# A change to a kernel

A Trainium2 kernel in raw Bass. Each change is traced through the code before it is run; then its result is given, and at the end why.

## The inputs

From the reference program:

~~~python
D_MODEL = 1024
BATCH = 1
SEQ = 512
DEPTH = 1
ATTN_WIDTH = D_MODEL // 2
POOL_WIDTH = D_MODEL - ATTN_WIDTH
DIFF_HEADS = 4
DIFF_HEAD_DIM = ATTN_WIDTH // DIFF_HEADS
DIFF_QK_DIM = DIFF_HEAD_DIM // 2
ROT_DIM = DIFF_QK_DIM // 4
ROPE_THETA = 500000.0
POOL_WINDOWS = (2, 4, 8, 16)
POOL_GROUPS = len(POOL_WINDOWS)
POOL_GROUP_DIM = POOL_WIDTH // POOL_GROUPS
IN_WIDTH = 3 * ATTN_WIDTH + POOL_WIDTH
N_EXPERTS = 32
TOP_K = 4
D_FF = D_MODEL
SWIGLU_ALPHA = 1.702
SWIGLU_LIMIT = 7.0
Q_BLOCK = 128
MOE_BLOCK = 128
EPS = 1e-5
kernel_name = "hymba_diffattn_pool_moe_block"
_drawn_inputs = setup_inputs
def setup_inputs(seed: int = 0) -> dict:
    key = jax.random.key(seed)
    ks = jax.random.split(key, 20)
    f32 = jnp.float32
    L = DEPTH
    nrm = lambda k, shape, s: jax.random.normal(k, shape, f32) * s
    x = jax.random.normal(ks[0], (BATCH, SEQ, D_MODEL), f32)
    start = jax.random.randint(ks[1], (BATCH, 1), 0, 4096, dtype=jnp.int32)
    positions = start + jnp.arange(SEQ, dtype=jnp.int32)[None, :]
    return {
        "x": x,
        "positions": positions,
        "attn_norm_w": 1.0 + nrm(ks[2], (L, D_MODEL), 0.02),
        "w_in": nrm(ks[3], (L, D_MODEL, IN_WIDTH), D_MODEL ** -0.5),
        "lambda_q1": nrm(ks[4], (L, DIFF_QK_DIM), 0.1),
        "lambda_k1": nrm(ks[5], (L, DIFF_QK_DIM), 0.1),
        "lambda_q2": nrm(ks[6], (L, DIFF_QK_DIM), 0.1),
        "lambda_k2": nrm(ks[7], (L, DIFF_QK_DIM), 0.1),
        "subln_w": 1.0 + nrm(ks[8], (L, DIFF_HEAD_DIM), 0.02),
        "pool_w": nrm(ks[9], (L, POOL_GROUPS, POOL_GROUP_DIM, POOL_GROUP_DIM), POOL_GROUP_DIM ** -0.5),
        "pool_scale": 1.0 + nrm(ks[10], (L, POOL_WIDTH), 0.02),
        "w_out": nrm(ks[11], (L, D_MODEL, D_MODEL), D_MODEL ** -0.5),
        "ffn_norm_w": 1.0 + nrm(ks[12], (L, D_MODEL), 0.02),
        "router_w": nrm(ks[13], (L, D_MODEL, N_EXPERTS), D_MODEL ** -0.5),
        "router_b": nrm(ks[14], (L, N_EXPERTS), 0.01),
        "w_gate_up": nrm(ks[15], (L, N_EXPERTS, D_MODEL, 2 * D_FF), D_MODEL ** -0.5),
        "b_gate_up": nrm(ks[16], (L, N_EXPERTS, 2 * D_FF), 0.01),
        "w_down": nrm(ks[17], (L, N_EXPERTS, D_FF, D_MODEL), D_FF ** -0.5),
        "b_down": nrm(ks[18], (L, N_EXPERTS, D_MODEL), 0.01),
        "final_norm_w": 1.0 + nrm(ks[19], (D_MODEL,), 0.02),
    }
def setup_inputs(seed=0):
    import zlib
    import numpy as np
    out = dict(_drawn_inputs(seed))
    spreads = {}
    factors = {'b_gate_up': 8.0, 'b_down': 8.0, 'final_norm_w': 2.829}
    for name, (base, spread) in spreads.items():
        noise = np.random.default_rng([zlib.crc32(name.encode()), seed]).standard_normal(out[name].shape)
        drawn = base * np.exp(spread * noise) if base else spread * noise
        out[name] = __import__('jax').numpy.asarray(drawn.astype(out[name].dtype))
    for name, factor in factors.items():
        out[name] = (out[name] * factor).astype(out[name].dtype)
    return out
~~~

## The kernel

This version passes the check below. Parts that the changes do not touch are left out, as marked.

~~~python
import concourse.bass as bass
from concourse import mybir
from contextlib import ExitStack
import math
import numpy as np
F32 = mybir.dt.float32
BF16 = mybir.dt.bfloat16
I32 = mybir.dt.int32
U32 = mybir.dt.uint32
ALU = mybir.AluOpType
ACT = mybir.ActivationFunctionType
AX = mybir.AxisListType.X
P = 128
S = 512
D = 1024
TT = S // P
KT = D // P
HEADS = 4
QKD = 64
ROT = 16
WINDOWS = (2, 4, 8, 16)
O_BANK = (5, 5, 4, 5)
POOL_ORDER = (3, 2, 1, 0)
NE = 32
TOPK = 4
F = D
FT = F // P
BLK = 128
HB = 32
HALF = BLK // 2
NB = 4
SUB = F // NB
MAX_EXTRA = 15
LAM_INIT = 0.8 - 0.6 * math.exp(0.0)
SCALE = QKD ** -0.5
EPS = 1e-5
ALPHA = 1.702
LIMIT = 7.0
THETA = 500000.0
NEG = -1.0e30
OUT_OF_TOKENS = 1024
OUT_OF_ROWS = 4096
# ... lines 43 to 46 left out
ROUND = 12582912.0
PI_SAFE = 3.1415925
AHEAD = 3
LOOP_DVE = 2 * 8
EXTRA_DVE = 9
Q_AT = NE + 2 + MAX_EXTRA
D_AT = Q_AT + NE + 1
class Count:
    def __init__(self, eng, sem):
        self.eng, self.sem, self.n, self.off = eng, sem, 0, None
    def tick(self, ins):
        ins.then_inc(self.sem, 1)
        self.n += 1
        return self
    def settle(self):
        if self.off is None:
            self.eng.wait_ge(self.sem, self.n)
        else:
            self.eng.wait_ge(self.sem, self.off + self.n)
def hybrid_block(nc, x, positions, attn_norm_w, w_in, lambda_q1, lambda_k1, lambda_q2, lambda_k2,
# ... lines 67 to 69 left out
    with ctx:
        def sb(name, shape, dt=F32):
            return ctx.enter_context(nc.sbuf_tensor(name, shape, dt))
        def sem(name):
            return ctx.enter_context(nc.semaphore(name))
        gu_slot = [sb("gu_slot_a", [P, KT, 2 * F]), sb("gu_slot_b", [P, KT, 2 * F])]
# ... lines 76 to 80 left out
        before = sb("before", [P, P], BF16)
        ones_h = sb("ones_h", [P, P], BF16)
        iota_n = sb("iota_n", [P, BLK])
# ... lines 84 to 90 left out
        counts_i = sb("counts_i", [1, D_AT + (NB - 1) * (NE + 1)], I32)
        slot_a = gu_slot[0][:, :, :].rearrange("p a b -> p (a b)")
        slot_b = gu_slot[1][:, :, :].rearrange("p a b -> p (a b)")
        def part(flat, at, *dims):
            n = int(np.prod(dims))
            v = flat[:, at:at + n]
            if len(dims) == 1:
                return v
            names = "abcd"[:len(dims)]
            return v.rearrange("p (%s) -> p %s" % (" ".join(names), " ".join(names)),
                               **dict(zip(names, dims)))
        h_t = part(slot_a, 0, KT, S)
        qk_tok = part(slot_a, 4096, 2, TT, 512)
        qk_t = part(slot_a, 8192, 2, HEADS, S)
        v_sb = part(slot_a, 12288, TT, 512)
        u_t = part(slot_a, 14336, TT, S)
        probs = part(slot_a, 4096, 2, 2, 512)
        mix = part(slot_a, 6144, 2, 512)
        mix_t = part(slot_a, 7168, 2, 512)
        xn1_sb = part(slot_a, 14336, 2, D)
        w_in_sb = gu_slot[1]
        w_out_sb = dn_slot
        sh = shared[:, :]
        x_sb = part(sh, 0, TT, D)
        cat_t = part(sh, 4096, KT, S)
        o_sb = part(sh, 8192, 2, HEADS, P)
        pool_tmp = gu_slot[1][:, KT - 1, 0:S]
        pool_w_sb = gu_slot[1][:, KT - 1, S:2 * S].rearrange("p (g c) -> p g c", g=4)
        pool_d = cat_t[:, 4:8, :]
        bias_rows = shared[0:3 * NE, 4096:4096 + 3 * F]
        xn_sb = part(sh, 8192, D)
        xg = part(sh, 0, D)
        xe_t = part(sh, 1024, 2, KT, BLK)
        spread = part(sh, 3072, 256).bitcast(BF16).rearrange("p (b r n) -> p b r n", b=NB, r=NB)
        bias_sel = part(sh, 3328, 32)[0:3 * NE, :].bitcast(BF16).rearrange("p (s n) -> p s n", s=2)
        y_rows = [part(sh, at, SUB) for at in (3392, 3648, 8016, 8272)]
        g_t = part(sh, 3904, 2, SUB)
        s_t = part(sh, 4416, 2, SUB)
# ... lines 129 to 146 left out
        count_f = part(sh, 7324, NE)
        over = part(sh, 7356, NE)
        over_sum = part(sh, 7388, NE)
        zero32 = part(sh, 7420, NE)
# ... lines 151 to 154 left out
        more = part(sh, 8784, NB - 1, NE)
        more_sum = part(sh, 8880, NB - 1, NE)
        q_f = part(sh, 8976, NE)
        q_total = part(sh, 9008, 1)
# ... lines 159 to 162 left out
        neg_lam = sm[:, 8:9]
# ... lines 164 to 189 left out
        AN, FN, PS, SL, POS = 0, 8, 16, 20, 32
        lam_in = part(sh, 7424, 256)[0:1, :].rearrange("p (a b c) -> p a b c", a=2, b=2)
        lam_pr = part(sh, 7680, 128)[0:1, :].rearrange("p (a c) -> p a c", a=2)
        lam_s = part(sh, 7808, 8)[0:1, :]
        ones_f = part(sh, 7824, P)[0:1, :]
# ... lines 195 to 203 left out
        ps = ctx.enter_context(nc.psum_tensor("ps", [P, 8, 512], F32))
        def x2h(i):
            return x_sb[:, i, :].rearrange("p (j t) -> p j t", j=KT)
        def bank4(b):
            return ps[:, b, :].rearrange("p (a c) -> p a c", a=4)
        def turned_act(b):
            return ps[:, 2 + b % 2, SUB * (b // 2):SUB * (b // 2) + SUB].rearrange("p (a t) -> p a t", a=2)
        x2_dram = nc.dram_tensor("x2_dram", [S, D], F32).ap()
        xn_dram = nc.dram_tensor("xn_dram", [S, D], F32).ap()
        ys_dram = nc.dram_tensor("ys_dram", [TOPK * S, D], F32).ap()
        x_tiles = x[0].rearrange("(i p) d -> i p d", p=P)
# ... lines 215 to 223 left out
        s_x = [sem(f"x_loaded{i}") for i in range(TT)]
        s_win = [sem(f"w_in_loaded{i}") for i in range(4)]
        s_wout = sem("w_out_loaded")
        s_small = sem("small_loaded")
        s_lam_in = sem("lambda_loaded")
# ... lines 229 to 233 left out
        dve_seq = sem("dve_seq")
# ... lines 235 to 239 left out
        vec_ready = sem("vectors_ready")
        lam_exp = sem("lambda_exp")
        lam_sum = sem("lambda_sum")
        lam_bc = sem("lambda_spread")
# ... lines 244 to 255 left out
        qkt_ready = sem("qk_t_ready")
# ... lines 257 to 260 left out
        scored = sem("scored")
# ... lines 262 to 323 left out
        moe_sum = sem("moe_summed")
        sumsq3 = sem("sumsq_final")
        rstd3_done = sem("rstd_final_done")
        out_ready = sem("out_tile_ready")
        out_stored = sem("out_stored")
        slot_free = sem("slot_free")
        ys_sb = part(slot_a, 0, TT, TOPK, D)
        x2_sb = part(slot_b, 0, TT, D)
        fnw_sb = part(slot_b, 4096, D)
        sq3 = part(slot_b, 5120, D)
        dn_last = part(slot_b, 8192, KT, D)
        block = ctx.enter_context(nc.Block())
        @block.sync
        def _(sp):
            for i in range(TT):
                sp.dma_start(x_sb[:, i, :], x_tiles[i]).then_inc(s_x[i], 16)
                if i == 0:
                    sp.wait_ge(s_small, 16 * 5)
                    sp.wait_ge(s_lam_in, 64)
            for s in range(4):
                sp.dma_start(w_in_sb[:, :, 512 * s:512 * s + 512],
                             w_in_v[:, :, 512 * s:512 * s + 512]).then_inc(s_win[s], 16)
            sp.dma_start(w_out_sb[:, :, :], w_out_v).then_inc(s_wout, 16)
            def load_gu(slot, e, chunks=range(KT), signal=None, n_gu=None, n_dn=None):
                src = w_gu_v[e] if isinstance(e, int) else \
                    w_gu_v[bass.ds(e, 1)].rearrange("a p j c -> (a p) j c")
                for c in chunks:
                    if n_gu is not None:
                        if c < AHEAD:
                            if n_dn is not None:
                                sp.wait_ge(dn_loaded[4 + c - AHEAD], n_dn)
                        else:
                            sp.wait_ge(gu_loaded[slot][c - AHEAD], n_gu + 16)
                    sp.dma_start(gu_slot[slot][:, c, :], src[:, c, :]).then_inc(signal or gu_loaded[slot][c], 16)
            def load_dn(e, signal=None, slot=None, n_gu=None, n_dn=None):
                src = w_dn_v[e] if isinstance(e, int) else \
                    w_dn_v[bass.ds(e, 1)].rearrange("a p j c -> (a p) j c")
                for c in range(4):
                    if n_gu is not None:
                        if c < AHEAD:
                            sp.wait_ge(gu_loaded[slot][KT + c - AHEAD], n_gu + 16)
                        else:
                            sp.wait_ge(dn_loaded[c - AHEAD], n_dn + 16)
                    sp.dma_start(dn_slot[:, 2 * c:2 * c + 2, :],
                                 src[:, 2 * c:2 * c + 2, :]).then_inc(signal or dn_loaded[c], 16)
            sp.wait_ge(u_proj, 4)
            load_gu(1, 0, range(KT - 1), n_gu=0)
            sp.wait_ge(pool_mm, 4)
            load_gu(1, 0, range(KT - 1, KT))
            sp.wait_ge(pv_done, 16)
            sp.wait_ge(o_copied, 16)
            load_gu(0, 1, n_gu=0)
# ... lines 376 to 378 left out
            def blocks_before(e):
                at = Q_AT + e if isinstance(e, int) else e + Q_AT
                return sp.value_load(counts_i[0:1, at:at + 1] if isinstance(e, int) else
                                     counts_i[0:1, bass.ds(at, 1)], min_val=1, max_val=NB * NE)
# ... lines 383 to 420 left out
        def _(pool):
# ... lines 422 to 428 left out
            nc.gpsimd.memset(half_neg, -0.5).then_inc(consts, 1)
            nc.gpsimd.memset(ones_f, 1.0).then_inc(consts, 1)
            seq.settle()
            for t in (ident, ident_h):
# ... lines 433 to 446 left out
            nc.gpsimd.iota(row_id, pattern=[[0, 1]], base=0, channel_multiplier=1,
                           allow_small_or_imprecise_dtypes=True).then_inc(consts, 1)
            nc.gpsimd.iota(iota_n[:, :], pattern=[[1, BLK]], base=0, channel_multiplier=0,
                           allow_small_or_imprecise_dtypes=True).then_inc(consts, 1)
            def rstd(sums, result, exponent, width, signal):
                seq.tick(nc.gpsimd.tensor_scalar(result, sums, 1.0 / width, EPS, ALU.mult, ALU.add))
                seq.settle()
                nc.gpsimd.tensor_tensor(result, result, exponent, ALU.pow).then_inc(signal, 1)
# ... lines 455 to 470 left out
            def o_rstds(i):
                pool.wait_ge(o_copied, 4 * i + 4)
                rstd(ss_o[:, i, :], rstd_o[:, i, :], half_neg[:, 0:4], P, o_rstd)
            pool.wait_ge(turned, 1)
            pool.wait_ge(lam_bc, 1)
            pool.wait_ge(v_proj, 4)
            pool.dma_start(pool_w_sb, pool_w[0].rearrange("g c d -> c g d")).then_inc(s_poolw, 16)
            pool.wait_ge(rows_ready, 3)
            for n, g in enumerate(POOL_ORDER):
# ... lines 480 to 491 left out
                seq.settle()
                nc.gpsimd.tensor_tensor(pool_d[:, g, :], src, u_t[:, g, :], ALU.subtract).then_inc(pooled, 1)
                pool.wait_ge(pooled, n + 1)
                o_rstds(n)
# ... lines 496 to 501 left out
            pool.wait_ge(tables, 1)
            def touch(at, signal=pool_touched):
                return nc.gpsimd.tensor_tensor(sm[:, 185 + at:186 + at], half_neg[:, 0:1], half_neg[:, 0:1],
                                               ALU.add).then_inc(signal, 1)
# ... lines 506 to 508 left out
                def rows_of(n_rows):
                    pool.indirect_dma_start(
                        out=xg[0:n_rows, :], out_offset=None, in_=xn_dram,
                        in_offset=bass.IndirectOffsetOnAxis(ap=idx_src[0:n_rows, b:b + 1], axis=0),
                        bounds_check=S - 1, oob_is_err=False).then_inc(gathered, 16)
# ... lines 514 to 520 left out
            def scatter(s, b, n_rows):
                pool.wait_ge(yr_ready, n_rows)
                touch(b)
                pool.indirect_dma_start(
                    out=ys_quarters, out_offset=bass.IndirectOffsetOnAxis(ap=idx_dst[:, s, b, :], axis=0),
                    in_=y_rows[b], in_offset=None,
                    bounds_check=NB * TOPK * S - 1, oob_is_err=False).then_inc(scattered[b], 16)
# ... lines 528 to 563 left out
        def _(act):
            seq = Count(act, act_seq)
            for at, w, n in ((AN, attn_norm_w, 8), (FN, ffn_norm_w, 8), (PS, pool_scale, 4), (SL, subln_w, 1)):
                act.wait_ge(rows_ready, 1)
                act.dma_start(rows[at:at + n, :], w[0].rearrange("(a b) -> a b", b=P)).then_inc(s_small, 16)
            act.dma_start(rows_i[POS:POS + 4, :], positions[0].rearrange("(a b) -> a b", b=P)).then_inc(s_small, 16)
            for a, (q, k) in enumerate(((lambda_q1, lambda_k1), (lambda_q2, lambda_k2))):
                act.dma_start(lam_in[:, a, 0, :], q).then_inc(s_lam_in, 16)
                act.dma_start(lam_in[:, a, 1, :], k).then_inc(s_lam_in, 16)
            for i in range(TT):
                act.wait_ge(s_x[i], 16)
# ... lines 575 to 581 left out
            act.dma_start(router_bias[:, :], router_b.to_broadcast([P, NE])).then_inc(s_router, 16)
            act.wait_ge(lam_sum, 1)
            nc.scalar.activation(lam_s[:, 2:4], lam_s[:, 0:2], ACT.Exp).then_inc(lam_exp, 1)
            act.wait_ge(ang_ready, 1)
            nc.scalar.activation(ang3, ang, ACT.Sin).then_inc(sincos, 1)
            nc.scalar.activation(ang4, ang2, ACT.Sin).then_inc(sincos, 1)
            def copy_qkt(n):
                s, i = divmod(n, TT)
                act.wait_ge(qk_turned, n + 1)
                nc.scalar.activation(qk_t[:, s, :, P * i:P * i + P], bank4(4 + n % 2), ACT.Copy).then_inc(qkt_ready, 1)
            for n in range(8):
                act.wait_ge(proj, n + 1)
# ... lines 594 to 601 left out
            def take_o(n):
                i, h = divmod(n, HEADS)
                act.wait_ge(pv_done, n + 1)
                if n == 0:
                    act.wait_ge(roped, 8)
                if h == 0 and i >= 2:
                    act.wait_ge(o_turned, i - 1)
                seq.tick(nc.scalar.activation(o_sb[:, i % 2, h, :], ps[:, 6, P * h:P * h + P], ACT.Square,
                                              accum_out=ss_o[:, i, h:h + 1]))
                seq.settle()
                nc.scalar.activation(o_sb[:, i % 2, h, :], ps[:, 6, P * h:P * h + P], ACT.Copy).then_inc(o_copied, 1)
# ... lines 613 to 655 left out
            def sigmoid(b, q):
                act.wait_ge(g_ready, q + 1)
                nc.scalar.activation(s_t[:, b % 2, :], g_t[:, b % 2, :], ACT.Sigmoid, scale=ALPHA).then_inc(sig_ready, 1)
            def gate_rows(s, b, q, n_before):
                act.wait_ge(scattered[b], n_before * 16 + 16)
                act.wait_ge(y_done, q + 2)
                nc.scalar.activation(y_rows[b], ps[:, 4 + b % 2, SUB:2 * SUB], ACT.Copy,
                                     scale=gate_col[:, s, b, :]).then_inc(yr_ready, 1)
# ... lines 664 to 699 left out
        def _(dve):
            V = nc.vector
            seq = Count(dve, dve_seq)
            V.memset(rows, 0.0).then_inc(rows_ready, 1)
            dve.wait_ge(s_small, 16 * 5)
            V.tensor_copy(rows[POS:POS + 4, :], rows_i[POS:POS + 4, :]).then_inc(rows_ready, 1)
            dve.wait_ge(consts, 10)
            seq.tick(V.tensor_scalar(edge, iota_n[:, 0:16], 1.0, None, ALU.add))
            seq.settle()
            V.reciprocal(edge, edge).then_inc(rows_ready, 1)
            dve.wait_ge(s_lam_in, 64)
            seq.tick(V.tensor_tensor(lam_pr, lam_in[:, :, 0, :], lam_in[:, :, 1, :], ALU.mult))
            seq.settle()
            V.reduce_sum(lam_s[:, 0:2], lam_pr, AX).then_inc(lam_sum, 1)
            def norm_x(i):
                dve.wait_ge(rstd_done, i + 1)
                if i >= 2:
                    dve.wait_ge(xn_turned, i - 1)
                V.tensor_scalar(xn1_sb[:, i % 2, :], x_sb[:, i, :], rstd_x[:, i:i + 1], None, ALU.mult).then_inc(xn_ready, 1)
            dve.wait_ge(turned, 1)
            V.tensor_copy(vec_t[:, :], ps[:, 3, 0:36]).then_inc(vec_ready, 1)
            dve.wait_ge(vec_ready, 1)
            norm_x(0)
            for i in range(TT):
                if i + 1 < TT:
                    norm_x(i + 1)
                dve.wait_ge(xn_turned, i + 1)
                for half in range(2):
                    V.tensor_tensor(h_t[:, 4 * half:4 * half + 4, P * i:P * i + P], bank4(4 + half),
                                    vec_t[:, AN + 4 * half:AN + 4 * half + 4, None].to_broadcast([P, 4, P]),
                                    ALU.mult).then_inc(ht_ready, 1)
                if i == 0:
                    dve.wait_ge(lam_exp, 1)
                    seq.tick(V.tensor_tensor(lam_s[:, 4:5], lam_s[:, 3:4], lam_s[:, 2:3], ALU.subtract))
                    seq.settle()
                    V.tensor_scalar(lam_s[:, 5:6], lam_s[:, 4:5], -LAM_INIT, None, ALU.add).then_inc(lam_sum, 1)
            inv_freq = np.float32(THETA) ** (-np.arange(0, ROT, 2, dtype=np.float32) / np.float32(ROT))
            for f in range(ROT // 2):
                seq.tick(V.tensor_scalar(ang[:, :, f], vec_t[:, POS:POS + 4], float(inv_freq[f]), None, ALU.mult))
            seq.settle()
            seq.tick(V.tensor_scalar(ang2, ang, 1.0 / (2 * math.pi), ROUND, ALU.mult, ALU.add))
            seq.settle()
# ... lines 742 to 747 left out
            seq.settle()
            seq.tick(V.tensor_scalar(ang3, ang2, math.pi, -2 * math.pi, ALU.is_gt, ALU.mult))
            seq.settle()
            seq.tick(V.tensor_tensor(ang2, ang2, ang3, ALU.add))
            seq.tick(V.tensor_scalar(ang, ang, PI_SAFE, -PI_SAFE, ALU.min, ALU.max))
            seq.settle()
            V.tensor_scalar(ang2, ang2, PI_SAFE, -PI_SAFE, ALU.min, ALU.max).then_inc(ang_ready, 1)
            dve.wait_ge(sincos, 2)
            seq.tick(V.tensor_copy(cos2[:, :, 0:8], ang4))
            seq.tick(V.tensor_copy(cos2[:, :, 8:16], ang4))
            seq.tick(V.tensor_copy(sin2[:, :, 8:16], ang3))
            seq.tick(V.tensor_scalar(sin2[:, :, 0:8], ang3, -1.0, None, ALU.mult))
            seq.settle()
            dve.wait_ge(lam_bc, 1)
            seq.tick(V.tensor_copy(neg_lam, ps[:, 7, 0:1]))
            for n in range(8):
                s, i = divmod(n, TT)
                dve.wait_ge(proj_copied, n + 1)
                src = ps[:, n % 4, :].rearrange("p (g d) -> p g d", g=8)
                dst = qk_tok[:, s, i, :].rearrange("p (g d) -> p g d", g=8)
                ra, rb = rot_a[:, n % 2], rot_b[:, n % 2]
                co = cos2[:, i, None, :].to_broadcast([P, 8, ROT])
                si = sin2[:, i, None, :].to_broadcast([P, 8, ROT])
                seq.tick(V.tensor_tensor(ra, src[:, :, 0:16], co, ALU.mult))
                seq.tick(V.tensor_tensor(rb[:, :, 0:8], src[:, :, 8:16], si[:, :, 0:8], ALU.mult))
                seq.tick(V.tensor_tensor(rb[:, :, 8:16], src[:, :, 0:8], si[:, :, 8:16], ALU.mult))
                seq.settle()
                V.tensor_tensor(dst[:, :, 0:16], ra, rb, ALU.add).then_inc(roped, 1)
            def evac_mix(n):
                w = P * (n // HEADS + 1)
                dve.wait_ge(mix_turned, n + 1)
                V.tensor_copy(mix_t[:, n % 2, 0:w], ps[:, 4 + n % 2, 0:w]).then_inc(mixt_ready, 1)
            def norm_o(i):
                dve.wait_ge(o_rstd, i + 1)
                V.tensor_tensor(o_sb[:, i % 2], o_sb[:, i % 2], rstd_o[:, i, :, None].to_broadcast([P, HEADS, P]),
                                ALU.mult).then_inc(o_normed, 1)
            def take_cat(i):
                dve.wait_ge(o_turned, i + 1)
                V.tensor_scalar(cat_t[:, 0:4, P * i:P * i + P], bank4(O_BANK[i]), vec_t[:, SL:SL + 1],
                                1.0 - LAM_INIT, ALU.mult, ALU.mult).then_inc(cat_attn, 1)
            for n in range(16):
                b, w = n % 2, P * (n // HEADS + 1)
                if n >= 10 and (n - 10) % 4 == 0:
                    take_cat((n - 10) // 4)
                dve.wait_ge(scored, n + 1)
                seq.tick(V.reduce_max(mx[:, b, :], ps[:, 2 * b:2 * b + 2, 0:w], AX))
                seq.settle()
# ... lines 795 to 801 left out
                seq.settle()
                V.tensor_tensor(coef[:, b, :], rsum[:, b, 1:2], neg_lam, ALU.mult).then_inc(coefed, 1)
                dve.wait_ge(scaled, n + 1)
                V.scalar_tensor_tensor(mix[:, b, 0:w], probs[:, b, 0, 0:w], rsum[:, b, 0:1], probs[:, b, 1, 0:w],
# ... lines 806 to 879 left out
            seq.settle()
            seq.tick(V.tensor_scalar(spot, spot, -1.0, None, ALU.add))
            seq.tick(V.tensor_copy(counts_i[0:1, 0:NE], ps[0:1, 5, 0:NE]))
            seq.tick(V.tensor_copy(count_f, ps[:, 5, 0:NE]))
            seq.tick(V.memset(zero32, 0.0))
            seq.settle()
            for b in range(1, NB):
                seq.tick(V.tensor_scalar(more[:, b - 1], count_f, float(HB * b), None, ALU.is_gt))
            seq.settle()
            for b in range(1, NB):
                seq.tick(V.tensor_tensor_scan(more_sum[:, b - 1], more[:, b - 1], zero32, 0.0, ALU.add, ALU.add))
            seq.settle()
            last = more_sum[0:1, :, NE - 1]
            for b in range(1, NB):
                at = D_AT + (b - 1) * (NE + 1) + NE
                seq.tick(V.tensor_copy(counts_i[0:1, at:at + 1], last[:, b - 1:b]))
            seq.tick(V.reduce_sum(q_total[0:1, :], last, AX))
            seq.settle()
            seq.tick(V.tensor_scalar(counts_i[0:1, Q_AT + NE:Q_AT + NE + 1], q_total[0:1, :], float(NE), None, ALU.add))
            seq.tick(V.tensor_tensor(more_sum, more_sum, more, ALU.subtract))
            seq.settle()
            seq.tick(V.reduce_sum(q_f, more_sum.rearrange("p b e -> p e b"), AX))
            for b in range(1, NB):
                at = D_AT + (b - 1) * (NE + 1)
                seq.tick(V.tensor_copy(counts_i[0:1, at:at + NE], more_sum[0:1, b - 1, :]))
            seq.settle()
            seq.tick(V.tensor_tensor(counts_i[0:1, Q_AT:Q_AT + NE], q_f[0:1, :], iota_n[0:1, 0:NE], ALU.add))
            def select_bias(s, e):
                src = sel3[:, e:e + 1] if isinstance(e, int) else sel3[:, bass.ds(e, 1)]
                seq.tick(V.tensor_copy(bias_sel[:, s, :], src.to_broadcast([3 * NE, HB])))
            def hot(e):
                src = spot[:, :, e:e + 1] if isinstance(e, int) else spot[:, :, bass.ds(e, 1)]
                V.tensor_tensor(one_hot, iota_n[:, None, :].to_broadcast([P, TT, BLK]),
                                src.to_broadcast([P, TT, BLK]), ALU.is_equal).then_inc(hot_ready, 1)
            def take_tokens(s, n):
                dve.wait_ge(idx_sum, n)
                seq.tick(V.tensor_scalar(token_sum, ps[:, 5, 0:1], float(OUT_OF_TOKENS), None, ALU.add))
                seq.settle()
                seq.tick(V.tensor_tensor(token_sum, token_sum, ps[:, 5, 1:2], ALU.add))
                seq.settle()
                V.tensor_copy(idx_src[:, s:s + 1], token_sum).then_inc(idx_ready, 1)
                V.tensor_copy(parts, ps[:, 5, 0:6]).then_inc(parts_ready, 1)
            def take_rows(s, n):
                dve.wait_ge(parts_spread, n)
                blocks = ps[:, 5, 8:8 + 6 * NB].rearrange("p (b c) -> p b c", b=NB)
                seq.tick(V.tensor_copy(tmp_a, blocks[:, :, 2:3]))
                seq.tick(V.tensor_copy(tmp_b, blocks[:, :, 0:1]))
                seq.settle()
                seq.tick(V.tensor_tensor(tmp_a, tmp_a, blocks[:, :, 3:4], ALU.add))
                seq.tick(V.tensor_tensor(tmp_b, tmp_b, blocks[:, :, 1:2], ALU.add))
                seq.settle()
                V.tensor_tensor(gate_col[:, s], tmp_a, blocks[:, :, 4:5], ALU.add).then_inc(gates_taken, 1)
                seq.tick(V.tensor_tensor(tmp_b, tmp_b, blocks[:, :, 5:6], ALU.add))
                seq.settle()
                V.tensor_scalar(idx_dst[:, s], tmp_b, float(NB), quarter_off, ALU.mult, ALU.add).then_inc(dst_taken, 1)
            def take_x(b, n):
                dve.wait_ge(x_turned, n)
                V.tensor_tensor(xe_t[:, b], ps[:, 6:8, :].rearrange("p a (c n) -> p (a c) n", c=4),
                                vec_t[:, FN:FN + 8, None].to_broadcast([P, KT, BLK]), ALU.mult).then_inc(xe_ready, 1)
            def clamp(b, q):
                dve.wait_ge(gu_done, q + 1)
                V.tensor_scalar(g_t[:, b % 2, :], ps[:, b % 2, 0:SUB], LIMIT, None, ALU.min).then_inc(g_ready, 1)
                V.tensor_scalar(u1_t[:, b % 2, :], ps[:, b % 2, SUB:2 * SUB], -LIMIT, LIMIT,
                                ALU.max, ALU.min).then_inc(gu_evac, 1)
            def glu(b, q):
                dve.wait_ge(sig_ready, q + 1)
                V.tensor_tensor(s_t[:, b % 2, :], g_t[:, b % 2, :], s_t[:, b % 2, :], ALU.mult).then_inc(glu_ready, 1)
                dve.wait_ge(gu_evac, q + 2)
                dve.wait_ge(glu_ready, q + 1)
                V.scalar_tensor_tensor(act_sb[:, b % 2, :], u1_t[:, b % 2, :], 1.0, s_t[:, b % 2, :],
                                       ALU.add, ALU.mult).then_inc(act_ready, 1)
            def take_act(b, q):
                dve.wait_ge(act_turned, q + 1)
                V.tensor_copy(act_t[b], turned_act(b)).then_inc(actt_ready, 1)
# ... lines 954 to 958 left out
            for b in range(NB):
                seq.tick(V.tensor_copy(spread[:, b], ident_h[:, None, HB * b:HB * b + HB].to_broadcast([P, NB, HB])))
            seq.settle()
            hot(0)
            take_tokens(0, 1)
            hot(1)
            take_rows(0, 1)
            seq.tick(V.tensor_scalar(over, count_f, float(BLK), None, ALU.is_gt))
            seq.settle()
            for j in (2, 3):
                seq.tick(V.scalar_tensor_tensor(over, count_f, float(BLK * j), over, ALU.is_gt, ALU.add))
                seq.settle()
            seq.tick(V.tensor_tensor_scan(over_sum, over, zero32, 0.0, ALU.add, ALU.add))
            seq.settle()
            seq.tick(V.tensor_tensor(ov_cmp, over_sum[:, None, :].to_broadcast([P, MAX_EXTRA, NE]),
# ... lines 974 to 1065 left out
            def finish_tile(i):
                dve.wait_ge(rstd3_done, i + 1)
                V.scalar_tensor_tensor(x2_sb[:, i, :], x2_sb[:, i, :], rstd_x[:, i:i + 1], fnw_sb,
                                       ALU.mult, ALU.mult).then_inc(out_ready, 1)
# ... lines 1070 to 1086 left out
        def _(pe):
            MM = nc.tensor.matmul
            TR = nc.tensor.transpose
            pe.wait_ge(consts, 10)
            pe.wait_ge(rows_ready, 2)
            TR(ps[:, 3, 0:36], rows, ident[0:36, 0:36]).then_inc(turned, 1)
            for i in range(TT):
                pe.wait_ge(xn_ready, i + 1)
                if i:
                    pe.wait_ge(ht_ready, 2 * i)
                for j in range(KT):
                    mm = TR(bank4(4 + j // 4)[:, j % 4, :], xn1_sb[:, i % 2, P * j:P * j + P], ident[:, :])
                mm.then_inc(xn_turned, 1)
            pe.wait_ge(lam_sum, 2)
            pe.wait_ge(vec_ready, 1)
            MM(ps[:, 7, 0:1], ones_f, lam_s[:, 5:6], start=True, stop=True).then_inc(lam_bc, 1)
            def turn_qk(n):
                s, i = divmod(n, TT)
                pe.wait_ge(roped, n + 1)
                if n < 2:
                    pe.wait_ge(ht_ready, 2 * TT)
                else:
                    pe.wait_ge(qkt_ready, n - 1)
                for h in range(HEADS):
                    mm = TR(bank4(4 + n % 2)[:, h, :], qk_tok[:, s, i, P * h:P * h + P], ident[:, :])
                mm.then_inc(qk_turned, 1)
            for n in range(8):
                s, i = divmod(n, TT)
                pe.wait_ge(s_win[s], 16)
                pe.wait_ge(ht_ready, 2 * i + 2)
                if n >= 4:
                    pe.wait_ge(roped, n - 3)
                for j in range(KT):
                    mm = MM(ps[:, n % 4, :], h_t[:, j, P * i:P * i + P], w_in_sb[:, j, 512 * s:512 * s + 512],
                            start=(j == 0), stop=(j == KT - 1))
                mm.then_inc(proj, 1)
                if n >= 2:
                    turn_qk(n - 2)
            pe.wait_ge(s_win[2], 16)
            for i in range(TT):
                pe.wait_ge(roped, 5 + i)
                for j in range(KT):
                    mm = MM(ps[:, i, :], h_t[:, j, P * i:P * i + P], w_in_sb[:, j, 1024:1536],
                            start=(j == 0), stop=(j == KT - 1))
                mm.then_inc(v_proj, 1)
                if i < 2:
                    turn_qk(6 + i)
            def scores(n):
                i, h = divmod(n, HEADS)
                b = n % 2
                if n == 0:
                    pe.wait_ge(qkt_ready, 8)
                if n < 2:
                    pe.wait_ge(v_ready, 2 * n + 2)
                else:
                    pe.wait_ge(exped, 2 * n - 2)
                for m in range(2):
                    r = slice(QKD * m, QKD * m + QKD)
                    o = ps[:, 2 * b + m, :]
                    MM(o[:, P * i:P * i + P], ident_h[:, :], causal[:, :], start=True, stop=False,
                       skip_group_check=True)
                    mm = MM(o[:, 0:P * (i + 1)], qk_t[r, 0, h, P * i:P * i + P], qk_t[r, 1, h, 0:P * (i + 1)],
                            start=False, stop=True, skip_group_check=True)
                mm.then_inc(scored, 1)
            def turn_mix(n):
                i = n // HEADS
                pe.wait_ge(mixed, n + 1)
                if n < 2:
                    pe.wait_ge(qkt_ready, 8)
                else:
                    pe.wait_ge(mixt_ready, n - 1)
                if n >= 9 and (n - 9) % 4 == 0:
                    pe.wait_ge(cat_attn, (n - 9) // 4 + 1)
                for kb in range(i + 1):
                    mm = TR(bank4(4 + n % 2)[:, kb, :], mix[:, n % 2, P * kb:P * kb + P], ident[:, :])
                mm.then_inc(mix_turned, 1)
            def pv(n):
                i, h = divmod(n, HEADS)
                pe.wait_ge(mixt_ready, n + 1)
                if n == 0:
                    pe.wait_ge(v_ready, TT)
                else:
                    pe.wait_ge(o_copied, n)
                for kb in range(i + 1):
                    mm = MM(ps[:, 6, P * h:P * h + P], mix_t[:, n % 2, P * kb:P * kb + P],
                            v_sb[:, kb, P * h:P * h + P], start=(kb == 0), stop=(kb == i))
                mm.then_inc(pv_done, 1)
            def turn_o(i, n_mix):
                pe.wait_ge(o_normed, i + 1)
                pe.wait_ge(mixt_ready, n_mix)
                for h in range(HEADS):
                    mm = TR(bank4(O_BANK[i])[:, h, :], o_sb[:, i % 2, h, :], ident[:, :])
                mm.then_inc(o_turned, 1)
            pe.wait_ge(s_win[3], 16)
            for n in range(16):
                scores(n)
# ... lines 1183 to 1204 left out
            for n, g in enumerate(POOL_ORDER):
                pe.wait_ge(pooled, n + 1)
                MM(ps[:, g, :], pool_w_sb[:, g, :], pool_d[:, g, :], start=True, stop=True).then_inc(pool_mm, 1)
            for i in (2, 3):
                turn_o(i, 16)
# ... lines 1210 to 1249 left out
            def sum_indices(e, n_hot):
                pe.wait_ge(hot_ready, n_hot)
                for i in range(TT):
                    r = table[:, i, e, :] if isinstance(e, int) else \
                        table[:, i, bass.ds(e, 1), :].rearrange("p a c -> p (a c)")
                    mm = MM(ps[:, 5, 0:6], one_hot[:, i, :], r, start=(i == 0), stop=(i == TT - 1))
                mm.then_inc(idx_sum, 1)
            def spread_parts(n):
                pe.wait_ge(parts_ready, n)
                for b in range(NB):
                    mm = MM(ps[:, 5, 8 + 6 * b:14 + 6 * b], spread[:, b].rearrange("p r n -> p (r n)"), parts,
                            start=True, stop=True)
                mm.then_inc(parts_spread, 1)
            def turn_x(n):
                pe.wait_ge(gathered, n * 16)
                for j in range(KT):
                    mm = TR(bank4(6 + j // 4)[:, j % 4, :], xg[:, P * j:P * j + P], ident[:, :])
                mm.then_inc(x_turned, 1)
            def gate_up(slot, s, b, q, n_loaded=None):
                pe.wait_ge(gu_evac, q if b else q + 1)
                for j in range(-1, KT):
                    if n_loaded is not None and j >= 0:
                        pe.wait_ge(gu_loaded[slot][j], n_loaded)
                    src = bias_parts[:, 0:2 * F] if j < 0 else gu_slot[slot][:, j, :]
                    src = src.rearrange("p (a c) -> p a c", a=2)
                    for r in range(NB):
                        mm = MM(ps[HB * r:HB * r + HB, b % 2, :].rearrange("p (a c) -> p a c", a=2),
                                bias_sel[:, s, :] if j < 0 else xe_t[:, s, j, HB * b:HB * b + HB],
                                src[:, :, SUB * r:SUB * r + SUB], start=(j < 0), stop=(j == KT - 1))
                mm.then_inc(gu_done, 1)
            def turn_act(b, q):
                pe.wait_ge(act_ready, q + 1)
                if b >= 2:
                    pe.wait_ge(actt_ready, q - 1)
                for a in range(2):
                    mm = TR(turned_act(b)[:, a, :], act_sb[:, b % 2, P * a:P * a + P], ident[:, :])
                mm.then_inc(act_turned, 1)
# ... lines 1287 to 1358 left out
_INS = ["x", "positions", "attn_norm_w", "w_in", "lambda_q1", "lambda_k1", "lambda_q2", "lambda_k2",
        "subln_w", "pool_w", "pool_scale", "w_out", "ffn_norm_w", "router_w", "router_b",
        "w_gate_up", "b_gate_up", "w_down", "b_down", "final_norm_w"]
def kernel(**inputs):
# ... lines 1363 to 1368 left out
    for name in _INS:
        a = _np.ascontiguousarray(inputs[name])
        arrays[f"in_{name}"] = a
        args.append(nc.dram_tensor(f"in_{name}", a.shape, _mybir.dt.from_np(a.dtype), kind="ExternalInput").ap())
    args.append(nc.dram_tensor("out_dram", (1, S, D), _mybir.dt.float32, kind="ExternalOutput").ap())
# ... lines 1374 to 1377 left out
~~~

## The check

Each version is built for the chip and then run in the instruction-level simulator with its race detector on. The run must end, and the outputs must be finite and agree with the reference within bounds. A version can fail by a data race, a semaphore race, a deadlock, NaN or inf, wrong values, a read of memory that it has not written, or a refusal by the build. The simulator fills memory that was never written with NaN and refuses most reads of bytes that still belong to an earlier tile.

## Change 1, to the kernel above

~~~diff
--- before.py
+++ after.py
@@ -110,12 +110,13 @@
         xn1_sb = part(slot_a, 14336, 2, D)
         w_in_sb = gu_slot[1]
         w_out_sb = dn_slot
+        q_wide = w_in_sb[:, :, 0:S].rearrange("p (h m) t -> p h m t", m=2)
         sh = shared[:, :]
         x_sb = part(sh, 0, TT, D)
         cat_t = part(sh, 4096, KT, S)
         o_sb = part(sh, 8192, 2, HEADS, P)
-        pool_tmp = gu_slot[1][:, KT - 1, 0:S]
-        pool_w_sb = gu_slot[1][:, KT - 1, S:2 * S].rearrange("p (g c) -> p g c", g=4)
+        pool_tmp = gu_slot[1][:, KT - 1, S:2 * S]
+        pool_w_sb = gu_slot[1][:, KT - 1, 2 * S:3 * S].rearrange("p (g c) -> p g c", g=4)
         pool_d = cat_t[:, 4:8, :]
         bias_rows = shared[0:3 * NE, 4096:4096 + 3 * F]
         xn_sb = part(sh, 8192, D)
@@ -327,6 +328,8 @@
         out_ready = sem("out_tile_ready")
         out_stored = sem("out_stored")
         slot_free = sem("slot_free")
+        wide_ready = sem("q_wide_ready")
+        lam_taken = sem("lambda_taken")
         ys_sb = part(slot_a, 0, TT, TOPK, D)
         x2_sb = part(slot_b, 0, TT, D)
         fnw_sb = part(slot_b, 4096, D)
@@ -335,14 +338,16 @@
         block = ctx.enter_context(nc.Block())
         @block.sync
         def _(sp):
-            for i in range(TT):
-                sp.dma_start(x_sb[:, i, :], x_tiles[i]).then_inc(s_x[i], 16)
-                if i == 0:
-                    sp.wait_ge(s_small, 16 * 5)
-                    sp.wait_ge(s_lam_in, 64)
-            for s in range(4):
+            def load_w_in(s):
                 sp.dma_start(w_in_sb[:, :, 512 * s:512 * s + 512],
                              w_in_v[:, :, 512 * s:512 * s + 512]).then_inc(s_win[s], 16)
+            for i in range(TT):
+                sp.dma_start(x_sb[:, i, :], x_tiles[i]).then_inc(s_x[i], 16)
+                if i == 1:
+                    sp.wait_ge(s_small, 16 * 5)
+                    load_w_in(0)
+            for s in range(1, 4):
+                load_w_in(s)
             sp.dma_start(w_out_sb[:, :, :], w_out_v).then_inc(s_wout, 16)
             def load_gu(slot, e, chunks=range(KT), signal=None, n_gu=None, n_dn=None):
                 src = w_gu_v[e] if isinstance(e, int) else \
@@ -366,6 +371,7 @@
                             sp.wait_ge(dn_loaded[c - AHEAD], n_dn + 16)
                     sp.dma_start(dn_slot[:, 2 * c:2 * c + 2, :],
                                  src[:, 2 * c:2 * c + 2, :]).then_inc(signal or dn_loaded[c], 16)
+            sp.wait_ge(scored, 16)
             sp.wait_ge(u_proj, 4)
             load_gu(1, 0, range(KT - 1), n_gu=0)
             sp.wait_ge(pool_mm, 4)
@@ -707,10 +713,6 @@
             seq.tick(V.tensor_scalar(edge, iota_n[:, 0:16], 1.0, None, ALU.add))
             seq.settle()
             V.reciprocal(edge, edge).then_inc(rows_ready, 1)
-            dve.wait_ge(s_lam_in, 64)
-            seq.tick(V.tensor_tensor(lam_pr, lam_in[:, :, 0, :], lam_in[:, :, 1, :], ALU.mult))
-            seq.settle()
-            V.reduce_sum(lam_s[:, 0:2], lam_pr, AX).then_inc(lam_sum, 1)
             def norm_x(i):
                 dve.wait_ge(rstd_done, i + 1)
                 if i >= 2:
@@ -728,11 +730,10 @@
                     V.tensor_tensor(h_t[:, 4 * half:4 * half + 4, P * i:P * i + P], bank4(4 + half),
                                     vec_t[:, AN + 4 * half:AN + 4 * half + 4, None].to_broadcast([P, 4, P]),
                                     ALU.mult).then_inc(ht_ready, 1)
-                if i == 0:
-                    dve.wait_ge(lam_exp, 1)
-                    seq.tick(V.tensor_tensor(lam_s[:, 4:5], lam_s[:, 3:4], lam_s[:, 2:3], ALU.subtract))
-                    seq.settle()
-                    V.tensor_scalar(lam_s[:, 5:6], lam_s[:, 4:5], -LAM_INIT, None, ALU.add).then_inc(lam_sum, 1)
+            dve.wait_ge(s_lam_in, 64)
+            seq.tick(V.tensor_tensor(lam_pr, lam_in[:, :, 0, :], lam_in[:, :, 1, :], ALU.mult))
+            seq.settle()
+            V.reduce_sum(lam_s[:, 0:2], lam_pr, AX).then_inc(lam_sum, 1)
             inv_freq = np.float32(THETA) ** (-np.arange(0, ROT, 2, dtype=np.float32) / np.float32(ROT))
             for f in range(ROT // 2):
                 seq.tick(V.tensor_scalar(ang[:, :, f], vec_t[:, POS:POS + 4], float(inv_freq[f]), None, ALU.mult))
@@ -752,14 +753,16 @@
             seq.tick(V.tensor_scalar(ang, ang, PI_SAFE, -PI_SAFE, ALU.min, ALU.max))
             seq.settle()
             V.tensor_scalar(ang2, ang2, PI_SAFE, -PI_SAFE, ALU.min, ALU.max).then_inc(ang_ready, 1)
+            dve.wait_ge(lam_exp, 1)
+            seq.tick(V.tensor_tensor(lam_s[:, 4:5], lam_s[:, 3:4], lam_s[:, 2:3], ALU.subtract))
+            seq.settle()
+            V.tensor_scalar(lam_s[:, 5:6], lam_s[:, 4:5], -LAM_INIT, None, ALU.add).then_inc(lam_sum, 1)
             dve.wait_ge(sincos, 2)
             seq.tick(V.tensor_copy(cos2[:, :, 0:8], ang4))
             seq.tick(V.tensor_copy(cos2[:, :, 8:16], ang4))
             seq.tick(V.tensor_copy(sin2[:, :, 8:16], ang3))
             seq.tick(V.tensor_scalar(sin2[:, :, 0:8], ang3, -1.0, None, ALU.mult))
             seq.settle()
-            dve.wait_ge(lam_bc, 1)
-            seq.tick(V.tensor_copy(neg_lam, ps[:, 7, 0:1]))
             for n in range(8):
                 s, i = divmod(n, TT)
                 dve.wait_ge(proj_copied, n + 1)
@@ -773,6 +776,15 @@
                 seq.tick(V.tensor_tensor(rb[:, :, 8:16], src[:, :, 0:8], si[:, :, 8:16], ALU.mult))
                 seq.settle()
                 V.tensor_tensor(dst[:, :, 0:16], ra, rb, ALU.add).then_inc(roped, 1)
+                if n == 5:
+                    dve.wait_ge(qkt_ready, 4)
+                    for m in range(2):
+                        mine, other = slice(QKD * m, QKD * m + QKD), slice(QKD * (1 - m), QKD * (1 - m) + QKD)
+                        V.memset(q_wide[other, :, m, :], 0.0).then_inc(wide_ready, 1)
+                        V.tensor_copy(q_wide[mine, :, m, :], qk_t[mine, 0]).then_inc(wide_ready, 1)
+            dve.wait_ge(lam_bc, 1)
+            V.tensor_copy(neg_lam, ps[:, 7, 0:1]).then_inc(lam_taken, 1)
+            dve.wait_ge(lam_taken, 1)
             def evac_mix(n):
                 w = P * (n // HEADS + 1)
                 dve.wait_ge(mix_turned, n + 1)
@@ -883,27 +895,6 @@
             seq.tick(V.tensor_copy(count_f, ps[:, 5, 0:NE]))
             seq.tick(V.memset(zero32, 0.0))
             seq.settle()
-            for b in range(1, NB):
-                seq.tick(V.tensor_scalar(more[:, b - 1], count_f, float(HB * b), None, ALU.is_gt))
-            seq.settle()
-            for b in range(1, NB):
-                seq.tick(V.tensor_tensor_scan(more_sum[:, b - 1], more[:, b - 1], zero32, 0.0, ALU.add, ALU.add))
-            seq.settle()
-            last = more_sum[0:1, :, NE - 1]
-            for b in range(1, NB):
-                at = D_AT + (b - 1) * (NE + 1) + NE
-                seq.tick(V.tensor_copy(counts_i[0:1, at:at + 1], last[:, b - 1:b]))
-            seq.tick(V.reduce_sum(q_total[0:1, :], last, AX))
-            seq.settle()
-            seq.tick(V.tensor_scalar(counts_i[0:1, Q_AT + NE:Q_AT + NE + 1], q_total[0:1, :], float(NE), None, ALU.add))
-            seq.tick(V.tensor_tensor(more_sum, more_sum, more, ALU.subtract))
-            seq.settle()
-            seq.tick(V.reduce_sum(q_f, more_sum.rearrange("p b e -> p e b"), AX))
-            for b in range(1, NB):
-                at = D_AT + (b - 1) * (NE + 1)
-                seq.tick(V.tensor_copy(counts_i[0:1, at:at + NE], more_sum[0:1, b - 1, :]))
-            seq.settle()
-            seq.tick(V.tensor_tensor(counts_i[0:1, Q_AT:Q_AT + NE], q_f[0:1, :], iota_n[0:1, 0:NE], ALU.add))
             def select_bias(s, e):
                 src = sel3[:, e:e + 1] if isinstance(e, int) else sel3[:, bass.ds(e, 1)]
                 seq.tick(V.tensor_copy(bias_sel[:, s, :], src.to_broadcast([3 * NE, HB])))
@@ -962,6 +953,27 @@
             hot(0)
             take_tokens(0, 1)
             hot(1)
+            for b in range(1, NB):
+                seq.tick(V.tensor_scalar(more[:, b - 1], count_f, float(HB * b), None, ALU.is_gt))
+            seq.settle()
+            for b in range(1, NB):
+                seq.tick(V.tensor_tensor_scan(more_sum[:, b - 1], more[:, b - 1], zero32, 0.0, ALU.add, ALU.add))
+            seq.settle()
+            last = more_sum[0:1, :, NE - 1]
+            for b in range(1, NB):
+                at = D_AT + (b - 1) * (NE + 1) + NE
+                seq.tick(V.tensor_copy(counts_i[0:1, at:at + 1], last[:, b - 1:b]))
+            seq.tick(V.reduce_sum(q_total[0:1, :], last, AX))
+            seq.settle()
+            seq.tick(V.tensor_scalar(counts_i[0:1, Q_AT + NE:Q_AT + NE + 1], q_total[0:1, :], float(NE), None, ALU.add))
+            seq.tick(V.tensor_tensor(more_sum, more_sum, more, ALU.subtract))
+            seq.settle()
+            seq.tick(V.reduce_sum(q_f, more_sum.rearrange("p b e -> p e b"), AX))
+            for b in range(1, NB):
+                at = D_AT + (b - 1) * (NE + 1)
+                seq.tick(V.tensor_copy(counts_i[0:1, at:at + NE], more_sum[0:1, b - 1, :]))
+            seq.settle()
+            seq.tick(V.tensor_tensor(counts_i[0:1, Q_AT:Q_AT + NE], q_f[0:1, :], iota_n[0:1, 0:NE], ALU.add))
             take_rows(0, 1)
             seq.tick(V.tensor_scalar(over, count_f, float(BLK), None, ALU.is_gt))
             seq.settle()
@@ -1090,16 +1102,13 @@
             pe.wait_ge(consts, 10)
             pe.wait_ge(rows_ready, 2)
             TR(ps[:, 3, 0:36], rows, ident[0:36, 0:36]).then_inc(turned, 1)
-            for i in range(TT):
+            def turn_xn(i):
                 pe.wait_ge(xn_ready, i + 1)
                 if i:
                     pe.wait_ge(ht_ready, 2 * i)
                 for j in range(KT):
                     mm = TR(bank4(4 + j // 4)[:, j % 4, :], xn1_sb[:, i % 2, P * j:P * j + P], ident[:, :])
                 mm.then_inc(xn_turned, 1)
-            pe.wait_ge(lam_sum, 2)
-            pe.wait_ge(vec_ready, 1)
-            MM(ps[:, 7, 0:1], ones_f, lam_s[:, 5:6], start=True, stop=True).then_inc(lam_bc, 1)
             def turn_qk(n):
                 s, i = divmod(n, TT)
                 pe.wait_ge(roped, n + 1)
@@ -1110,6 +1119,8 @@
                 for h in range(HEADS):
                     mm = TR(bank4(4 + n % 2)[:, h, :], qk_tok[:, s, i, P * h:P * h + P], ident[:, :])
                 mm.then_inc(qk_turned, 1)
+            turn_xn(0)
+            turn_xn(1)
             for n in range(8):
                 s, i = divmod(n, TT)
                 pe.wait_ge(s_win[s], 16)
@@ -1120,6 +1131,11 @@
                     mm = MM(ps[:, n % 4, :], h_t[:, j, P * i:P * i + P], w_in_sb[:, j, 512 * s:512 * s + 512],
                             start=(j == 0), stop=(j == KT - 1))
                 mm.then_inc(proj, 1)
+                if n < 2:
+                    turn_xn(n + 2)
+                if n == 3:
+                    pe.wait_ge(lam_sum, 2)
+                    MM(ps[:, 7, 0:1], ones_f, lam_s[:, 5:6], start=True, stop=True).then_inc(lam_bc, 1)
                 if n >= 2:
                     turn_qk(n - 2)
             pe.wait_ge(s_win[2], 16)
@@ -1136,16 +1152,17 @@
                 b = n % 2
                 if n == 0:
                     pe.wait_ge(qkt_ready, 8)
+                    pe.wait_ge(wide_ready, 4)
+                    pe.wait_ge(lam_taken, 1)
                 if n < 2:
                     pe.wait_ge(v_ready, 2 * n + 2)
                 else:
                     pe.wait_ge(exped, 2 * n - 2)
                 for m in range(2):
-                    r = slice(QKD * m, QKD * m + QKD)
                     o = ps[:, 2 * b + m, :]
                     MM(o[:, P * i:P * i + P], ident_h[:, :], causal[:, :], start=True, stop=False,
                        skip_group_check=True)
-                    mm = MM(o[:, 0:P * (i + 1)], qk_t[r, 0, h, P * i:P * i + P], qk_t[r, 1, h, 0:P * (i + 1)],
+                    mm = MM(o[:, 0:P * (i + 1)], q_wide[:, h, m, P * i:P * i + P], qk_t[:, 1, h, 0:P * (i + 1)],
                             start=False, stop=True, skip_group_check=True)
                 mm.then_inc(scored, 1)
             def turn_mix(n):
~~~

### Trace

1. Hunks in order.
- `q_wide` is a view of `w_in_sb[:, :, 0:S]`. `pool_tmp` moves to columns 512:1024 of chunk 7, and `pool_w_sb` to 1024:1536.
- New semaphores are `wide_ready` and `lam_taken`.
- SP: section 0 of `w_in` loads between x tiles 1 and 2. The `s_lam_in` wait goes, and the `s_small` wait moves to i == 1.
- SP: `scored` 16 is awaited before `load_gu(1, 0, ...)`.
- DVE: the lambda product moves after the norm loop and the lambda difference after `ang_ready`. The `neg_lam` copy moves after the rope loop, signals `lam_taken`, and stops being a tick.
- DVE: at n == 5 of the rope loop `q_wide` is filled.
- DVE: the counting block moves after `hot(1)`.
- PE: `turn_xn` is interleaved with the projections, and the lambda matmul sits at n == 3 without the `vec_ready` wait. Scores use `q_wide` with 128 contraction rows.

2. Shape of `q_wide`. `w_in_sb` is `gu_slot[1]`, `[128, 8, 2048]` F32. Splitting the dim of 8 into (4, 2) makes `q_wide[:, h, m, :]` equal to chunk 2h+m, columns 0:512. `q_wide[mine, :, m, :]` is [64, 4, 512], and so is `qk_t[mine, 0]`. Start partitions are 0 and 64, equal for input and output. The matmul operands are [128, 128] and [128, 128(i+1)], F32, at most 512 columns. All are legal.

3. Are the q weights still being read when `q_wide` is written? Trip n = 5 waits `proj_copied` 6, and the printed ACT loop waits `proj, n + 1` before each copy. Projections 0..5 are therefore finished, and only n = 0..3 read section 0. Projections 6 and 7 read columns 512:1024. The Trainium skill's TensorE page has matmuls complete in program order, so no reader of section 0 remains.

4. Is the source complete? `dve.wait_ge(qkt_ready, 4)` covers n = 0..3, which is s = 0 and i = 0..3, all of `qk_t[:, 0]`. Later ACT copies write `qk_t[:, 1]`. For each m the memset covers the other 64 partitions and the copy its own 64, so four instructions fill every byte and give `wide_ready` 4. PE waits for 4 before scores(0). The full contraction adds zero times finite k values, giving the same sum as the old 64-row slice.

5. Can DVE hang at n = 5 on `qkt_ready` 4? It needs `turn_qk(3)`, issued by PE at n = 5 after projection 5, with `roped` 4 and `qkt_ready` 2. DVE has already reached `roped` 6. If ACT takes that copy a trip or two later it needs `proj` 7 or 8; PE trips 6 and 7 need `roped` 3 and 4 for projections, 5 and 6 for `turn_qk(4)` and `turn_qk(5)`. `turn_qk(5)` itself needs `qkt_ready` 4, and `proj` 8 is signalled before it. None of this needs `roped` 7. Part of the ACT loop is left out, but it is unchanged. No cycle appears.

6. The norm interleave, by hand. `turn_xn(0)` gives `xn_turned` 1. DVE has issued norm_x(1), then two scalings give `ht_ready` 2. `turn_xn(1)` needs `xn_ready` 2 and `ht_ready` 2. Projection 0 needs `s_win[0]` and `ht_ready` 2. `turn_xn(2)` needs `xn_ready` 3 (norm_x(2), after `xn_turned` 1) and `ht_ready` 4, from i = 1 after `xn_turned` 2. Projection 1 needs 4; `turn_xn(3)` needs `xn_ready` 4 and `ht_ready` 6. Projections 2 and 3 need 6 and 8. Banks 4 and 5 pass to `turn_qk(0)` and `turn_qk(1)` only after `ht_ready` 8. Every wait has an earlier supplier.

7. The lambda chain. DVE gives `lam_sum` 1 after the norm loop, which needs PE only up to `turn_xn(3)`. ACT then does Exp and waits `ang_ready`. DVE signals `ang_ready`, then waits `lam_exp`, gives `lam_sum` 2 and waits `sincos`. ACT reaches both Sin activations without PE. PE at n = 2 waits `roped` 1, which no longer needs `lam_bc`. PE at n = 3 finds `lam_sum` 2 on its way. This runs through.

8. The lost `vec_ready` wait on PE guarded the DVE read of `ps[:, 3, 0:36]` against projection 3 writing bank 3. DVE itself waits `vec_ready` before any norm, and projection 3 waits `ht_ready` 8, signalled later. The order survives transitively.

9. Bank 7. The matmul writes it at n = 3; DVE reads it after n = 7, behind `lam_bc`. Between them PE writes banks 0..3 and 4..5. Later users of bank 7 may sit in left-out lines, but those follow scores(0), which waits `lam_taken` 1. DVE also waits `lam_taken` before `coef` reads `neg_lam`.

10. Lambda buffers live at sh 7424..7952, inside `pool_d` (6144..8192). Pool writes `pool_d` only after `lam_bc` 1 and `v_proj` 4; all lambda reads precede `lam_bc`. Could rope scratch alias `ones_f` or `lam_s`, now that rope may run before `lam_bc`? Those definitions are left out, so no alias is visible. `take_o`'s wait on `roped` 8 before writing `o_sb` (8192 up) suggests the scratch lies there, without proving it.

11. Pool's moved buffers. `pool_w_sb` overwrites v weights of chunk 7 after Pool waits `v_proj` 4. `pool_tmp` overwrites k weights of chunk 7, later on the same queue, and k projections precede `v_proj` in PE order. Neither meets `q_wide` (columns 0:512) or section 3 (1536:2048), used by the u projection.

12. Reload of slot 1. Chunks 0..6 wait `scored` 16 and `u_proj` 4; chunk 7 adds `pool_mm` 4. Scores(15)'s last matmul carries the sixteenth increment, so all `q_wide` reads are over. Nothing printed among the scores waits for `gu_loaded`, and w_out is issued earlier. No hang follows.

13. SP order. `s_small` 80 comes from five ACT DMAs gated only by `rows_ready` 1. `w_in` bytes are not the x tiles' bytes. DVE still waits `s_lam_in` 64 before reading `lam_in`.

14. The counting block. `count_f` and `zero32` are still written and settled at the old place, and each producer inside the block is settled before use. The last write to `counts_i` is settled inside `take_rows`. Does a reader get released sooner? The signal for it is left out, after 974; the overflow block, printed after the moved one, runs on past the cut, so a signal after both is the natural reading. `more` and `more_sum` (8784..8976) overlap `xn_sb`, used earlier, so a later write is no worse. Nothing printed between writes those addresses.

15. The tick count falls by one for `neg_lam`; `Count.n` is kept by Python, so `settle` follows. `LOOP_DVE` and `EXTRA_DVE` count ticks of bodies the diff does not touch.

16. Weighing: no fault is found. The riskiest new access is the `q_wide` write into live weight storage, closed by `proj_copied` 6, `wide_ready` 4 and `scored` 16. The residue is the unseen counts signal and scratch addresses. The forecast is a pass.

Verdict before the run: it passes the check (chance of passing: 87 in 100).

### Result

The version passed the check.

## Why change 1 passed

A near version failed with a data race:

~~~text
PsumBankConflict: PSUM bank conflict (core 0): PE WRITE(ps) and the earlier DVE READ(ps) both use PSUM bank 7, partitions 0-31, and nothing orders them: the earlier instruction is DVE instruction #80 and engine PE is only synchronized with DVE instructions through #79.
Prior Instruction I-1897 : DVE TensorCopy wait:S[lambda_spread]>=1 out=[dt.float32@small_set+8:[[200, 128], [1, 1]]] in=[dt.float32@ps_set+3584:[[4096, 128], [1, 1]]]  update:S[dve_seq]++1
[cut]
~~~

From that version to this one:

~~~diff
--- before.py
+++ after.py
@@ -116,6 +116,6 @@
         cat_t = part(sh, 4096, KT, S)
         o_sb = part(sh, 8192, 2, HEADS, P)
-        pool_tmp = gu_slot[1][:, KT - 1, 0:S]
-        pool_w_sb = gu_slot[1][:, KT - 1, S:2 * S].rearrange("p (g c) -> p g c", g=4)
+        pool_tmp = gu_slot[1][:, KT - 1, S:2 * S]
+        pool_w_sb = gu_slot[1][:, KT - 1, 2 * S:3 * S].rearrange("p (g c) -> p g c", g=4)
         pool_d = cat_t[:, 4:8, :]
         bias_rows = shared[0:3 * NE, 4096:4096 + 3 * F]
@@ -330,4 +330,5 @@
         slot_free = sem("slot_free")
         wide_ready = sem("q_wide_ready")
+        lam_taken = sem("lambda_taken")
         ys_sb = part(slot_a, 0, TT, TOPK, D)
         x2_sb = part(slot_b, 0, TT, D)
@@ -783,5 +784,6 @@
                         V.tensor_copy(q_wide[mine, :, m, :], qk_t[mine, 0]).then_inc(wide_ready, 1)
             dve.wait_ge(lam_bc, 1)
-            seq.tick(V.tensor_copy(neg_lam, ps[:, 7, 0:1]))
+            V.tensor_copy(neg_lam, ps[:, 7, 0:1]).then_inc(lam_taken, 1)
+            dve.wait_ge(lam_taken, 1)
             def evac_mix(n):
                 w = P * (n // HEADS + 1)
@@ -1152,4 +1154,5 @@
                     pe.wait_ge(qkt_ready, 8)
                     pe.wait_ge(wide_ready, 4)
+                    pe.wait_ge(lam_taken, 1)
                 if n < 2:
                     pe.wait_ge(v_ready, 2 * n + 2)
~~~

The easiest place to break was PSUM bank 7. The change moves `V.tensor_copy(neg_lam, ps[:, 7, 0:1])` from before the rope loop to after it. At the old place the copy came ahead of every `roped` increment on DVE, and it was a tick that later `seq.settle()` calls in the rope loop waited for, so PE's waits on `roped` also covered it. After the move no `roped` increment follows the copy.

The near version kept the copy as `seq.tick(...)`. Its message names that copy, "DVE instruction #80", as the earlier read of bank 7 and says PE "is only synchronized with DVE instructions through #79". The PE instruction's own line is cut from the message, so which write into bank 7 it is cannot be read there.

This version gives the copy `.then_inc(lam_taken, 1)`, and scores(0) has `pe.wait_ge(lam_taken, 1)`, so every PE write issued after that is ordered behind the read. `dve.wait_ge(lam_taken, 1)` replaces the lost tick for the later read of `neg_lam` in `coef`. The deciding rule, that two engines' accesses to one bank must be ordered, is in the message and on the Trainium skill's PSUM page.

The near version also left `pool_tmp` at columns 0:512 of chunk 7, inside `q_wide`; the message shown reports bank 7 only, so it says nothing of that overlap.

On a chip. No chip run of this version is shown, and a pass in the simulator leaves that open.

The trace in hindsight. The forecast was right. Step 9 decided it: "those follow scores(0), which waits `lam_taken` 1", though of the later bank 7 writers only `turn_x` is printed, and its call is left out. Step 11 closed the other hazard, the Pool buffers against `q_wide` columns 0:512.

Step 13 holds: four of the five DMAs, for norm, ffn, pool scale and subln, come directly after a wait for `rows_ready` 1, and the positions DMA is issued behind those waits in ACT's own instruction order, so it is gated by them too. The total of 80 stands.

Step 14 says the last write to `counts_i` "is settled inside `take_rows`"; its first `seq.settle()` does cover that tick, so this holds. The step guessed at the unseen counts signal, and step 10 at scratch addresses. The pass settles both doubts for the simulator only.

To carry over. When a PSUM read moves past the increments that used to order it before another engine's next write to that bank, check that the read, or a later compute instruction of its engine, gets an increment and that the writer waits for it.
